# A change to a kernel

A Trainium2 kernel in raw Bass. Each change is traced through the code before it is run; then its result is given, and at the end why.

## The inputs

From the reference program:

~~~python
D_MODEL = 1024
BATCH = 1
SEQ = 1024
DEPTH = 1
DEC_BATCH = 8
DEC_SEQ = 4
PAST_LEN = 1024
PAGE_SIZE = 128
N_HEADS = 8
HEAD_DIM = 64
KV_HEADS = 4
ATT_WIDTH = N_HEADS * HEAD_DIM
IDX_HEADS = 8
IDX_DIM = 64
TOPK_MAX = 256
Q_BLOCK = 128
HG_HEADS = 4
HG_KDIM = 128
HG_VDIM = 128
HG_KWIDTH = HG_HEADS * HG_KDIM
HG_VWIDTH = HG_HEADS * HG_VDIM
HG_CHUNK = 64
D_FF = 2816
ROPE_THETA = 10000.0
NORM_EPS = 1e-6
_SEGMENTS = (ATT_WIDTH, KV_HEADS * HEAD_DIM, KV_HEADS * HEAD_DIM,
             IDX_HEADS * IDX_DIM, IDX_DIM, IDX_HEADS,
             HG_KWIDTH, HG_KWIDTH, HG_VWIDTH, HG_VWIDTH,
             D_MODEL, D_MODEL)
IN_COLS = sum(_SEGMENTS)
kernel_name = 'hybrid_dsa_hgrn2_macaron_step'
F32 = jnp.float32
~~~

The reference program's inputs, by name, type and shape:

~~~text
x_prompt: float32 [1, 1024, 1024]
x_sample: float32 [8, 4, 1024]
cache_k: float32 [1, 80, 128, 4, 64]
cache_v: float32 [1, 80, 128, 4, 64]
cache_idx_k: float32 [1, 80, 128, 64]
state_hgrn: float32 [1, 8, 4, 128, 128]
page_table: int32 [8, 8]
hg_lower_bound: float32 [2, 512]
ffn1_norm: float32 [1, 1024]
ffn1_w_gate: float32 [1, 1024, 2816]
ffn1_w_up: float32 [1, 1024, 2816]
ffn1_w_down: float32 [1, 2816, 1024]
mix_norm: float32 [1, 1024]
w_in: float32 [1, 1024, 5704]
q_norm: float32 [1, 64]
k_norm: float32 [1, 64]
hg_norm: float32 [1, 128]
w_branch_attn: float32 [1, 512, 1024]
w_branch_hgrn: float32 [1, 512, 1024]
w_out: float32 [1, 1024, 1024]
ffn2_norm: float32 [1, 1024]
ffn2_w_gate: float32 [1, 1024, 2816]
ffn2_w_up: float32 [1, 1024, 2816]
ffn2_w_down: float32 [1, 2816, 1024]
~~~

## The kernel

This version passes the check below. Parts that the changes do not touch are left out, as marked.

~~~python
import math
from contextlib import ExitStack
import numpy as np
import concourse.bass as bass
from concourse import mybir
from concourse.bass import DynSlice
F32 = mybir.dt.float32
F32R = mybir.dt.float32r
I32 = mybir.dt.int32
ACT = mybir.ActivationFunctionType
ALU = mybir.AluOpType
AX = mybir.AxisListType
P = 128
D = 1024
KD = D // P
SEQ = 1024
TILES = SEQ // P
TT = TILES + 1
DB, DT = 8, 4
NS = DB * DT
T = SEQ + NS
CH = 352
NCH = T // CH
TP = 1152
CHW = 384
CHUNK = [(0, 384), (384, 384), (768, 288)]
FF = 2816
NFF = FF // P
PAIRS = NFF // 2
EPS = 1e-6
UNIT = 1024
# ... lines 32 to 41 left out
        for sem in self.cleared:
# ... lines 43 to 50 left out
    def sem(self, name):
        self.sems.append(self.nc.alloc_semaphore(name=f"{self.tag}_{name}"))
        return self.sems[-1]
# ... lines 54 to 56 left out
        for sem in Scope.retired:
            pool.sem_clear(sem)
        self.cleared = list(Scope.retired)
def split_product(nc, out, w_hi, w_lo, x_hi, x_lo, first, last):
    nc.tensor.matmul(out, w_hi, x_hi, start=first, stop=False)
    nc.tensor.matmul(out, w_hi, x_lo, start=False, stop=False)
    return nc.tensor.matmul(out, w_lo, x_hi, start=False, stop=last)
RAW = 3
QS = 2 * NCH
OUTS_PER = NCH * KD
LOGS = "natural_log_exp_and_others"
def feed_forward(nc, tag, xT, hhi, hlo, gain, w_gate, w_up, w_down, ident, ones, x_in=None, gain_row=None, next_gain=None,
                 y_out=None, constants=None, x_out=None):
    HALF = KD // 2
    LAST = PAIRS - 1
    E0 = NCH if x_in is not None else 0
    with Scope(nc, tag) as s:
        raw = s.sb("raw", [P, RAW, UNIT])
        whi = s.sb("whi", [P, 6, UNIT], F32R)
        wlo = s.sb("wlo", [P, 6, UNIT], F32R)
        ahi = s.sb("ahi", [P, 2, TP], F32R)
        alo = s.sb("alo", [P, 2, TP], F32R)
        act_out = s.sb("silu", [P, 2, CHW])
        prod = s.sb("prod", [P, CHW])
        room = s.sb("room", [P, 12 * CHW])
        g = s.sb("gain", [P, KD])
        small = s.sb("small", [P, 4, TT])
        gu = s.ps("gu", [P, 2, 2, 512])
        dn = s.ps("dn", [P, 4, 512])
        rows = [room[:, n * D:(n + 1) * D] for n in range(3)]
        gain_rows = room[:, 3 * D:4 * D]
        junk = room[:, 4 * D:4 * D + D // 2].bitcast(mybir.dt.bfloat16)
        sq = room[:, 0:2 * CHW].rearrange("p (a b) -> p a b", a=2)
        full = room[:, 2 * CHW:10 * CHW].rearrange("p (a b) -> p a b", a=KD)
# ... lines 91 to 99 stand in the diff
        w_hi_done, w_lo_done = s.sem("w_hi_done"), s.sem("w_lo_done")
        gu_done, silu_done, prod_done = s.sem("gu_done"), s.sem("silu_done"), s.sem("prod_done")
        a_hi_done, a_lo_done = s.sem("a_hi_done"), s.sem("a_lo_done")
        down_done, down_added = s.sem("down_done"), s.sem("down_added")
        if x_in is not None:
            row_loaded = [s.sem(f"row_loaded{n}") for n in range(3)]
            row_squared, row_logged, row_rooted = s.sem("row_squared"), s.sem("row_logged"), s.sem("row_rooted")
            row_var_ready, row_scaled = s.sem("row_var_ready"), s.sem("row_scaled")
# ... lines 108 to 111 left out
        if y_out is not None:
# ... lines 113 to 119 left out
        def cols(c):
            return slice(CHUNK[c][0], CHUNK[c][0] + CHUNK[c][1])
        def size(c):
            return CHUNK[c][1]
        def width(n):
            return P if n < TILES else NS
        def tokens(n):
# ... lines 127 to 132 stand in the diff
        def _(sp):
            def load(i, u, wait=True):
                if wait:
                    sp.wait_ge(w_lo_done, 6 * i + u - RAW + 1)
                if u < 4:
                    src = (wg, wu)[u % 2][:, :, DynSlice((2 * i + u // 2) * P, P)]
                    dst = raw[:, u % RAW, :].rearrange("p (k f) -> p k f", k=KD)
                else:
                    src = wd[DynSlice(2 * i + u - 4, 1)].rearrange("a p n -> (a p) n")
                    dst = raw[:, u % RAW, :]
                sp.dma_start(dst, src).then_inc(raw_loaded[u % RAW], 16)
            if x_in is not None:
# ... lines 145 to 163 left out
                if next_gain is not None:
                    sp.dma_start(g[:, :], next_gain).then_inc(gain_in, 16)
# ... lines 166 to 176 left out
            if x_out is not None:
                for c in range(NCH):
                    sp.wait_ge(down_added, added_through(c))
                    sp.dma_start(x_out[:, :, cols(c)], xT[:, :, cols(c)]).then_inc(x_stored, 16)
                sp.wait_ge(x_stored, 16 * NCH)
            if y_out is not None:
# ... lines 183 to 191 left out
        def _(pool):
            s.clear_retired(pool)
            def lo(i, u):
                pool.wait_ge(w_hi_done, 6 * i + u + 1)
                nc.gpsimd.tensor_tensor(wlo[:, u, :], raw[:, u % RAW, :], whi[:, u, :], ALU.subtract).then_inc(w_lo_done, 1)
            pool.wait_ge(w_lo_done, 4)
            lo(0, 4)
            lo(0, 5)
            for u in range(4):
                lo(1, u)
            with pool.Fori(1, LAST) as i:
                lo(i, 4)
                lo(i, 5)
                for u in range(4):
# ... lines 206 to 211 stand in the diff
                act.wait_ge(row_loaded[n % 3], 16 * (n // 3) + 16)
                w = width(n)
                nc.scalar.activation(junk[0:w, :], rows[n % 3][0:w, :], ACT.Square, accum_out=sumsq[0:w, n:n + 1]
                                     ).then_inc(row_squared, 1)
            def row_inverse_root(n):
                w = width(n)
                act.wait_ge(row_var_ready, n + 1)
                nc.scalar.activation(row_root[0:w, n:n + 1], row_var[0:w, n:n + 1], ACT.Ln).then_inc(row_logged, 1)
                act.wait_ge(row_logged, n + 1)
                nc.scalar.activation(row_root[0:w, n:n + 1], row_root[0:w, n:n + 1], ACT.Exp, scale=-0.5
                                     ).then_inc(row_rooted, 1)
            def keep_x_low(n):
                act.wait_ge(x_turned, 2 * n + 1)
                nc.scalar.activation(xT[:, 0:HALF, tokens(n)], dn[:, 0, :].rearrange("p (a b) -> p a b", b=P)[:, :, 0:width(n)],
                                     ACT.Copy).then_inc(x_low_kept, 1)
            def keep_y_hi(n):
                for h in range(2):
                    act.wait_ge(y_turned, 2 * n + h + 1)
                    nc.scalar.activation(hhi[:, h * HALF:(h + 1) * HALF, tokens(n)], dn[:, 2 + h, :].rearrange(
# ... lines 231 to 241 stand in the diff
                act.wait_ge(var_ready, e - E0 + 1)
                if e > E0:
                    act.wait_ge(scaled, 2 * (e - E0))
                nc.scalar.activation(root[:, 0:w], var[:, 0:w], ACT.Ln).then_inc(logged, 1)
                act.wait_ge(logged, e - E0 + 1)
                nc.scalar.activation(root[:, 0:w], root[:, 0:w], ACT.Exp, scale=-0.5).then_inc(rooted, 1)
# ... lines 248 to 254 stand in the diff
                    nc.scalar.activation(hhi[:, k, cols(c)], full[:, k, 0:size(c)], ACT.Copy).then_inc(h_hi_done, 1)
            def hi(i, u):
                if u < 4:
                    if not isinstance(i, int) or i:
                        act.wait_ge(gu_done, QS * i)
                elif not isinstance(i, int) or i:
                    act.wait_ge(down_done, OUTS_PER * i)
                act.wait_ge(raw_loaded[u % RAW], 32 * i + 16 * (u // RAW) + 16)
                nc.scalar.activation(whi[:, u, :], raw[:, u % RAW, :], ACT.Copy).then_inc(w_hi_done, 1)
            def silu(i, q):
                act.wait_ge(gu_done, QS * i + q + 1)
                w = size(q // 2)
                nc.scalar.activation(act_out[:, q % 2, 0:w], gu[:, q % 2, 0, 0:w], ACT.Silu).then_inc(silu_done, 1)
            nc.scalar.preload_act_table_set(LOGS)
            if x_in is not None:
# ... lines 270 to 298 left out
            else:
# ... lines 300 to 302 left out
                square(1)
                hi(0, 1)
                h_hi(0)
# ... lines 306 to 308 left out
                square(2)
                h_hi(1)
                inverse_root(2)
                silu(0, 0)
                h_hi(2)
                silu(0, 1)
                hi(0, 4)
                hi(0, 5)
            for q in range(2, QS):
                silu(0, q)
            for u in range(4):
                hi(1, u)
            with act.Fori(1, LAST) as i:
                hi(i, 4)
                hi(i, 5)
                for q in range(QS):
                    silu(i, q)
                for u in range(4):
# ... lines 327 to 343 stand in the diff
                for n in range(TT):
                    act.wait_ge(high_turned, n + 1)
                    if n >= 2:
                        act.wait_ge(row_stored[n % 2], 16 * (n // 2))
                    nc.scalar.activation(rows_out[n % 2][0:width(n), HALF * P:D], gu[0:width(n), n % 2, 1, :], ACT.Copy
                                         ).then_inc(high_kept, 1)
        @block.vector
        def _(dve):
# ... lines 352 to 356 left out
            def newton(r, v, t):
                done(nc.vector.tensor_tensor(t, r, r, ALU.mult))
                done(nc.vector.tensor_tensor(t, t, v, ALU.mult))
                done(nc.vector.tensor_scalar(t, t, -0.5, 1.5, ALU.mult, ALU.add))
                done(nc.vector.tensor_tensor(r, r, t, ALU.mult))
            def row_variance(n):
                w = width(n)
                dve.wait_ge(row_squared, n + 1)
                nc.vector.tensor_scalar(row_var[0:w, n:n + 1], sumsq[0:w, n:n + 1], 1.0 / D, EPS, ALU.mult, ALU.add
                                        ).then_inc(row_var_ready, 1)
            def keep_x_high(n):
                dve.wait_ge(x_turned, 2 * n + 2)
                nc.vector.tensor_copy(xT[:, HALF:KD, tokens(n)], dn[:, 1, :].rearrange("p (a b) -> p a b", b=P)[:, :, 0:width(n)]
# ... lines 370 to 381 left out
            def keep_y_lo(n):
                for h in range(2):
                    k = slice(h * HALF, (h + 1) * HALF)
                    dve.wait_ge(y_hi_kept, 2 * n + h + 1)
                    nc.vector.tensor_tensor(hlo[:, k, tokens(n)], dn[:, 2 + h, :].rearrange("p (a b) -> p a b", b=P)[
                        :, :, 0:width(n)], hhi[:, k, tokens(n)], ALU.subtract).then_inc(y_lo_kept, 1)
            def lo(u):
                dve.wait_ge(w_hi_done, u + 1)
# ... lines 390 to 398 stand in the diff
                                        ).then_inc(var_ready, 1)
            def refine(e):
                w = size(e % NCH)
                dve.wait_ge(rooted, e - E0 + 1)
# ... lines 403 to 409 stand in the diff
                if e > E0 and k % HALF == 0:
                    dve.wait_ge(h_lo_done, 2 * (e - E0) + k // HALF - 1)
                m = nc.vector.scalar_tensor_tensor(full[:, k, 0:size(c)], xT[:, k, cols(c)], g[:, k:k + 1],
                                                   root[:, 0:size(c)], ALU.mult, ALU.mult)
                if k % HALF == HALF - 1:
                    m.then_inc(scaled, 1)
            def h_lo(e, h):
                c = e % NCH
                k = slice(h * HALF, (h + 1) * HALF)
                dve.wait_ge(h_hi_done, 2 * (e - E0) + h + 1)
                nc.vector.tensor_tensor(hlo[:, k, cols(c)], full[:, k, 0:size(c)], hhi[:, k, cols(c)], ALU.subtract
                                        ).then_inc(h_lo_done, 1)
            def normalise(e):
                refine(e)
                for k in range(KD):
                    scale(e, k)
                h_lo(e, 0)
                h_lo(e, 1)
            def product(i, q):
                c, b = q // 2, q % 2
                w = size(c)
                dve.wait_ge(silu_done, QS * i + q + 1)
                if not isinstance(i, int) or i or q:
                    dve.wait_ge(a_lo_done, QS * i + q)
                nc.vector.tensor_tensor(prod[:, 0:w], act_out[:, b, 0:w], gu[:, b, 1, 0:w], ALU.mult).then_inc(prod_done, 1)
                dve.wait_ge(prod_done, QS * i + q + 1)
                if not isinstance(i, int) or i:
                    dve.wait_ge(down_done, OUTS_PER * i)
                nc.vector.tensor_copy(ahi[:, b, cols(c)], prod[:, 0:w]).then_inc(a_hi_done, 1)
                dve.wait_ge(a_hi_done, QS * i + q + 1)
                nc.vector.tensor_tensor(alo[:, b, cols(c)], prod[:, 0:w], ahi[:, b, cols(c)], ALU.subtract
                                        ).then_inc(a_lo_done, 1)
            def add_down(i, j):
# ... lines 443 to 449 stand in the diff
                for n in range(3):
                    row_in(n)
                    if n:
                        keep_y_lo(n - 1)
                lo(0)
                lo(1)
                keep_y_lo(2)
# ... lines 457 to 462 left out
                for q in range(2):
                    product(0, q)
# ... lines 465 to 468 left out
            else:
                variance(0)
                lo(0)
                dve.wait_ge(gain_in, 16)
                refine(0)
                for k in range(KD):
                    scale(0, k)
                lo(1)
                h_lo(0, 0)
                h_lo(0, 1)
                variance(1)
                lo(2)
                lo(3)
                normalise(1)
                variance(2)
                product(0, 0)
                normalise(2)
                product(0, 1)
            for q in range(2, QS):
                product(0, q)
            for j in range(OUTS_PER):
                add_down(0, j)
            with dve.Fori(1, LAST) as i:
                for q in range(QS):
# ... lines 493 to 516 stand in the diff
                n = 0
                for c in range(NCH):
                    for k in range(KD):
                        add_down(LAST, c * KD + k)
                        if c and k == 1 or c == NCH - 1 and k == KD - 1:
                            while n < tiles_within(c - 1 if k == 1 else c):
                                dve.wait_ge(low_turned, n + 1)
                                if n >= 2:
                                    dve.wait_ge(row_stored[n % 2], 16 * (n // 2))
                                nc.vector.tensor_copy(rows_out[n % 2][0:width(n), 0:HALF * P], gu[0:width(n), n % 2, 0, :]
# ... lines 527 to 529 left out
        def _(pe):
            def turn_x(n):
                w = width(n)
                pe.wait_ge(row_loaded[n % 3], 16 * (n // 3) + 16)
                for h in range(2):
                    if n:
                        pe.wait_ge((x_low_kept, x_high_kept)[h], n)
                    for k in range(HALF):
                        m = nc.tensor.transpose(dn[:, h, k * P:k * P + w], rows[n % 3][0:w, (4 * h + k) * P:(4 * h + k + 1) * P],
                                                ident[0:w, 0:w])
                    m.then_inc(x_turned, 1)
            def turn_y(n):
                w = width(n)
                pe.wait_ge(row_scaled, n + 1)
                for h in range(2):
                    if n:
                        pe.wait_ge(y_lo_kept, 2 * n - 1 + h)
                    for k in range(HALF):
                        m = nc.tensor.transpose(dn[:, 2 + h, k * P:k * P + w],
                                                rows[n % 3][0:w, (4 * h + k) * P:(4 * h + k + 1) * P], ident[0:w, 0:w])
                    m.then_inc(y_turned, 1)
            def turn_back(n):
                pe.wait_ge(down_added, added_through(next(c for c in range(NCH) if n < tiles_within(c))))
                w = width(n)
                for h in range(2):
                    if n >= 2:
                        pe.wait_ge((low_kept, high_kept)[h], n - 1)
                    else:
                        pe.wait_ge(prod_done, QS * PAIRS)
                    for k in range(HALF):
                        m = nc.tensor.transpose(gu[0:w, n % 2, h, k * P:(k + 1) * P],
                                                xT[:, 4 * h + k, n * P:n * P + w], ident[:, :])
# ... lines 562 to 572 stand in the diff
                    pe.wait_ge(squared, KD * (e - E0) + k + 1)
                    nc.tensor.matmul(out, ones[:, :], sq[:, k % 2, 0:w], start=(k == 0), stop=(k == KD - 1)
                                     ).then_inc(summed, 1)
            def gate_up(i, q, between=None):
                c, b = q // 2, q % 2
                if c == 0:
                    pe.wait_ge(w_lo_done, 6 * i + 2 * b + 2)
                if not isinstance(i, int) or QS * i + q >= 2:
                    pe.wait_ge(prod_done, QS * i + q - 1)
                for m in range(2):
                    u = 2 * b + m
                    for k in range(KD):
                        if isinstance(i, int) and i == 0 and b == 0 and m == 0 and k % HALF == 0:
                            if x_in is not None:
                                pe.wait_ge(y_lo_kept, 2 * tiles_within(c) - 1 + k // HALF)
                            else:
                                pe.wait_ge(h_lo_done, 2 * c + 1 + k // HALF)
                        w = slice(k * P, (k + 1) * P)
                        last = split_product(nc, gu[:, b, m, 0:size(c)], whi[:, u, w], wlo[:, u, w], hhi[:, k, cols(c)],
                                             hlo[:, k, cols(c)], k == 0, k == KD - 1)
                        if between and k % HALF == HALF - 1 and (m, k) != (1, KD - 1):
                            between(4 * q + 2 * m + k // HALF)
                last.then_inc(gu_done, 1)
                if between:
                    between(4 * q + 3)
            def down(i, j):
                c, k = j // KD, j % KD
                if j == 0:
                    pe.wait_ge(w_lo_done, 6 * i + 6)
# ... lines 602 to 611 stand in the diff
                n = 3 + slot // 4 * 2 + slot % 2
                if slot % 4 < 2:
                    turn_x(n)
                else:
                    turn_y(n)
            if x_in is not None:
                pe.wait_ge(ident_in, 16)
# ... lines 619 to 624 left out
                for q in range(3):
                    gate_up(0, q, rows_between)
            else:
                for e in range(NCH):
                    sums(e)
                for q in range(3):
                    gate_up(0, q)
            for q in range(3, QS):
                gate_up(0, q)
            for j in range(OUTS_PER):
                down(0, j)
            with pe.Fori(1, LAST) as i:
                for q in range(QS):
# ... lines 638 to 655 stand in the diff
                    down(LAST, j)
                    c = j // KD
                    if c and j % KD == 1 or j == OUTS_PER - 1:
                        while n < tiles_within(c - 1 if j < OUTS_PER - 1 else c):
                            turn_back(n)
                            n += 1
HD = 64
HEADS, KV = 8, 4
CW = 256
# ... lines 665 to 671 left out
WS = 4
KI_COLS = HD + HEADS
def newton_rsqrt(nc, done, root, var, tmp):
    done(nc.vector.tensor_tensor(tmp, root, root, ALU.mult))
    done(nc.vector.tensor_tensor(tmp, tmp, var, ALU.mult))
    done(nc.vector.tensor_scalar(tmp, tmp, -0.5, 1.5, ALU.mult, ALU.add))
    done(nc.vector.tensor_tensor(root, root, tmp, ALU.mult))
def token_projections(nc, hhi, hlo, w_in, q_gain, k_gain, cos, sin, ident, qT_d, kT_d, qiT_d, kiT_d, wi_d, hv_d,
# ... lines 680 to 683 left out
    with Scope(nc, "tok") as s:
        raw = s.sb("raw", [P, 2, KD, CW])
        whi = s.sb("whi", [P, WS, KD, CW], F32R)
        wlo = s.sb("wlo", [P, WS, KD, CW], F32R)
        taken = s.sb("taken", [P, 4, CW])
        sq = s.sb("sq", [P, 2, CW])
# ... lines 690 to 705 left out
        w_hi_done, w_lo_done = s.sem("w_hi_done"), s.sem("w_lo_done")
# ... lines 707 to 731 left out
        def _(sp):
            def load(c):
                if c >= 2:
                    sp.wait_ge(w_lo_done, c - 1)
                w, at = width(c), CHUNKS[c][1]
                sp.dma_start(raw[:, c % 2, :, 0:w], wv[:, :, at:at + w]).then_inc(w_loaded[c % 2], 16)
# ... lines 738 to 787 left out
        def _(pool):
            s.clear_retired(pool)
            for c in range(NC):
                w = width(c)
                pool.wait_ge(w_hi_done, c + 1)
                nc.gpsimd.tensor_tensor(wlo[:, c % WS, :, 0:w], raw[:, c % 2, :, 0:w], whi[:, c % WS, :, 0:w],
                                        ALU.subtract).then_inc(w_lo_done, 1)
        @block.tensor
        def _(pe):
# ... lines 797 to 806 left out
            for m in range(M):
                c, n = STEPS[m]
                w = width(c)
                if n == 0:
                    pe.wait_ge(w_lo_done, c + 1)
# ... lines 812 to 824 left out
        def _(act):
            def hi(c):
# ... lines 827 to 830 left out
                nc.scalar.activation(whi[:, c % WS, :, 0:w], raw[:, c % 2, :, 0:w], ACT.Copy).then_inc(w_hi_done, 1)
# ... lines 832 to 847 left out
            for m in range(M):
# ... lines 849 to 854 left out
                if normed(m):
                    act.wait_ge(take_done, m + 1)
                    nc.scalar.activation(sq[:, m % 2, :], taken[:, m % 4, :], ACT.Square).then_inc(sq_done, 1)
# ... lines 858 to 865 left out
        def _(dve):
# ... lines 867 to 882 left out
            for m in range(M):
# ... lines 884 to 919 left out
                else:
# ... lines 921 to 927 left out
                    nc.vector.tensor_tensor(o, a, b, ALU.add).then_inc(out_done, 1)
# ... lines 929 to 943 left out
def index_scores(nc, scores, qiT_d, kiT_d, wi_d, pages, pages_in, same_token, new_floor, ident):
    with Scope(nc, "idx") as s:
# ... lines 946 to 1005 left out
        def _(pool):
# ... lines 1007 to 1009 left out
            for b in range(DB):
                for x in range(2):
                    cols = slice(x * 512, (x + 1) * 512)
# ... lines 1013 to 1017 left out
                    nc.gpsimd.tensor_copy(past_lo[HD:P, b % 2, cols], past_lo[0:HD, b % 2, cols]).then_inc(lo_raised, 1)
# ... lines 1019 to 1029 left out
        def _(pe):
# ... lines 1031 to 1043 left out
            for b in range(DB):
# ... lines 1045 to 1048 left out
                for half in range(2):
                    r = slice(half * HD, (half + 1) * HD)
                    q_h, q_l = wide_hi[r, b * P:(b + 1) * P], wide_lo[r, b * P:(b + 1) * P]
                    for x in range(2):
                        cols = slice(x * 512, (x + 1) * 512)
                        split_product(nc, big[:, (3 * half + x) * 512:(3 * half + x + 1) * 512], q_h, q_l,
                                      past_hi[r, b % 2, cols], past_lo[r, b % 2, cols], b == 0, b == DB - 1)
                    cols = slice(SEQ + DT * b, SEQ + DT * (b + 1))
# ... lines 1057 to 1087 left out
        def _(act):
# ... lines 1089 to 1092 left out
            for b in range(DB):
                for x in range(2):
                    cols = slice(x * 512, (x + 1) * 512)
# ... lines 1096 to 1098 left out
                    nc.scalar.activation(past_hi[0:HD, b % 2, cols], turned[0:HD, x, :], ACT.Copy).then_inc(past_hi_done, 1)
                for x in range(2):
                    cols = slice(x * 512, (x + 1) * 512)
# ... lines 1102 to 1107 left out
            for half in range(2):
                nc.scalar.activation(relus[:, half, 0:SW], big[:, half * 1536:half * 1536 + SW], ACT.Relu,
                                     scale=HD ** -0.5).then_inc(sample_relu, 1)
# ... lines 1111 to 1125 left out
        def _(dve):
# ... lines 1127 to 1134 left out
            for b in range(DB):
                for x in range(2):
                    cols = slice(x * 512, (x + 1) * 512)
# ... lines 1138 to 1165 left out
def select_keys_and_project(nc, scores, masks, hhi, hlo, w_in, feat_d, table, pages, pages_in, cache_k):
    with Scope(nc, "sel") as s:
        raw = s.sb("raw", [P, 2, UNIT], align=512)
        whi = s.sb("whi", [P, 2, UNIT], F32R)
        wlo = s.sb("wlo", [P, 2, UNIT], F32R)
# ... lines 1171 to 1184 left out
        w_hi_done, w_lo_done = s.sem("w_hi_done"), s.sem("w_lo_done")
# ... lines 1186 to 1205 left out
        def _(sp):
            def body(n, i, pair, first):
                kind, col, _, at = SECTIONS[n]
                for u in range(2):
                    if not first:
                        sp.wait_ge(w_lo_done, 2 * pair + u - 1)
# ... lines 1212 to 1221 left out
        def _(pool):
            s.clear_retired(pool)
            def body(n, i, pair, first):
                for u in range(2):
                    pool.wait_ge(w_hi_done, 2 * pair + u + 1)
                    nc.gpsimd.tensor_tensor(wlo[:, u, :], raw[:, u, :], whi[:, u, :], ALU.subtract).then_inc(w_lo_done, 1)
            sections(pool, body)
        @block.tensor
        def _(pe):
            def body(n, i, pair, first):
                for u in range(2):
                    pe.wait_ge(w_lo_done, 2 * pair + u + 1)
                    for c in range(NCH):
                        cols, w_c = slice(CHUNK[c][0], CHUNK[c][0] + CHUNK[c][1]), CHUNK[c][1]
# ... lines 1236 to 1244 left out
        def _(act):
            def hi(u, pair):
                act.wait_ge(w_loaded[u], 16 * pair + 16)
                nc.scalar.activation(whi[:, u, :], raw[:, u, :], ACT.Copy).then_inc(w_hi_done, 1)
            def body(n, i, pair, first, last=False):
                kind, _, _, at = SECTIONS[n]
                for u in range(2):
# ... lines 1252 to 1254 left out
                    for c in range(NCH):
                        cols, w_c = slice(CHUNK[c][0], CHUNK[c][0] + CHUNK[c][1]), CHUNK[c][1]
# ... lines 1257 to 1261 left out
                        nc.scalar.activation(stage[:, u, 0, cols], proj[:, u, c, 0:w_c], func).then_inc(proj_read, 1)
# ... lines 1263 to 1277 left out
        def _(dve):
            steps = [0]
            def count_all(r):
                for x in range(SLABS):
# ... lines 1282 to 1285 left out
                    nc.vector.tensor_scalar(flags[:, 0:n], scores[:, x, 0:n], thr[:, x:x + 1].bitcast(F32), None,
                                            ALU.is_ge, ALU.add, accum_out=count[:, x:x + 1]).then_inc(passes, 1)
                dve.wait_ge(passes, SLABS * (r + 1))
            def done(ins, at=None):
                ins.then_inc(step, 1)
                steps[0] += 1
                dve.wait_ge(step, steps[0] if at is None else at)
# ... lines 1293 to 1322 left out
def attention(nc, mixed_d, masks, pages, first_pages_in, table, qT_d, kT_d, v_prompt, v_sample, cache_k, cache_v, causal, own,
# ... lines 1324 to 1326 left out
    with Scope(nc, "att") as s:
# ... lines 1328 to 1378 left out
        SCALE = HD ** -0.5
# ... lines 1380 to 1591 left out
        def _(act):
# ... lines 1593 to 1609 left out
            for a in range(len(steps) + 5):
                if a < len(steps):
# ... lines 1612 to 1620 left out
                    nc.scalar.activation(probs[:, a % 3, 0:n], logits[:, a % 2, 0:n], ACT.Exp, bias=bias[:, a % 2:a % 2 + 1],
                                         scale=SCALE, accum_out=mass[:, t % 2, h:h + 1]).then_inc(exp_done, 1)
# ... lines 1623 to 1643 left out
        def _(dve):
# ... lines 1645 to 1656 left out
            for G in range(2):
                nc.vector.tensor_tensor_reduce(logits[:, G, :], masks[:, SLABS - 1, :], big[:, 1536 * G:1536 * G + SW], 1.0,
                                               FLOOR, ALU.add, ALU.max, top[:, G:G + 1]).then_inc(s_logits, 1)
# ... lines 1660 to 1679 left out
            for a in range(len(steps) + 5):
# ... lines 1681 to 1695 left out
                if a < len(steps):
# ... lines 1697 to 1704 left out
                    nc.vector.tensor_tensor_reduce(logits[:, a % 2, 0:n], m, big[:, a % 2 * 1024:a % 2 * 1024 + n], 1.0,
                                                   FLOOR, ALU.add, ALU.max, top[:, a % 2:a % 2 + 1]).then_inc(masked, 1)
# ... lines 1707 to 1720 left out
UW = SEQ // 2 + NS
def recurrence(nc, mixed_d, feat_d, hv_d, state_in, state_prompt, state_sample, bound, hg_gain, resets, level_masks, owner,
               ident, ones, xT, x_d, x_in, w_raw, load_first):
    with Scope(nc, "hg") as s:
# ... lines 1725 to 1745 left out
        sq = s.sb("sq", [P, UW])
# ... lines 1747 to 1783 left out
        squared, summed, var_ready, logged, rooted, multiplied, factor_ready, root_ready, normed, rec_ready = (
            s.sem("squared"), s.sem("summed"), s.sem("var_ready"), s.sem("logged"), s.sem("rooted"), s.sem("multiplied"),
# ... lines 1786 to 1820 left out
        def _(sp):
# ... lines 1822 to 1860 left out
            def unit(h, u, after, before):
# ... lines 1862 to 1865 left out
                if before:
                    store(*before, waited=after is not None)
# ... lines 1868 to 1885 left out
        def _(pool):
# ... lines 1887 to 1893 left out
            def refine(h, u):
                V, w = 2 * h + u, WIDTH[u]
                pool.wait_ge(factor_ready, V + 1)
                nc.gpsimd.tensor_tensor(root[:, 0:w], root[:, 0:w], tmp[:, 0:w], ALU.mult).then_inc(root_ready, 1)
# ... lines 1898 to 1918 left out
        def _(act):
# ... lines 1920 to 1923 left out
            def logs(h, u):
# ... lines 1925 to 1928 left out
                nc.scalar.activation(kL[:, NL - 1, COLS[u]], kL[:, NL - 1, COLS[u]], ACT.Copy,
                                     scale=omlb[:, DynSlice(h, 1)]).then_inc(k_ready, 1)
# ... lines 1931 to 1967 left out
            def square(h, u):
                V, w = 2 * h + u, WIDTH[u]
                act.wait_ge(o_kept, chunks_through(h, u))
                wait(act, root_ready, V)
                nc.scalar.activation(sq[:, 0:w], oT[:, COLS[u]], ACT.Square).then_inc(squared, 1)
            def inverse_root(h, u):
                V, w = 2 * h + u, WIDTH[u]
                act.wait_ge(var_ready, V + 1)
# ... lines 1976 to 1978 left out
                nc.scalar.activation(root[:, 0:w], root[:, 0:w], ACT.Exp, scale=-0.5).then_inc(rooted, 1)
# ... lines 1980 to 2021 left out
        def _(dve):
# ... lines 2023 to 2029 left out
            nc.vector.tensor_tensor(lsum[:, :], lexp[:, 0, :], lexp[:, 1, :], ALU.add).then_inc(bound_step, 1)
# ... lines 2031 to 2035 left out
            nc.vector.tensor_scalar(omlb[:, :], lb[:, :], -1.0, 1.0, ALU.mult, ALU.add).then_inc(bound_ready, 1)
            dve.wait_ge(bound_ready, 2)
            def forget(h, u):
                dve.wait_ge(f_loaded[u], 16 * h + 16)
                nc.vector.tensor_scalar(f[:, COLS[u]], f[:, COLS[u]], omlb[:, DynSlice(h, 1)], lb[:, DynSlice(h, 1)],
                                        ALU.mult, ALU.add).then_inc(f_ready, 1)
# ... lines 2042 to 2053 left out
            def distances(h, u, passes):
                U = 2 * h + u
                lo = COLS[u].start
                for n in passes:
# ... lines 2058 to 2070 left out
                    else:
# ... lines 2072 to 2077 left out
                        last = nc.vector.tensor_tensor(half(kL[:, n - 1, x], n, 0), half(kk[:, x], n, 0), at, ALU.add)
# ... lines 2079 to 2093 left out
            def chunk(h, n):
# ... lines 2095 to 2105 left out
                if n < TILES:
                    nc.vector.tensor_tensor(kept[:, 0:4, :], kept[:, 0:4, :], kept[:, 4:8, :], ALU.add).then_inc(folded, 1)
                    dve.wait_ge(folded, F + 1)
                    nc.vector.tensor_tensor(kept[:, 0:2, :], kept[:, 0:2, :], kept[:, 2:4, :], ALU.add).then_inc(folded, 1)
                    dve.wait_ge(folded, F + 2)
                    wait(dve, o_done, TT * h + max(n - 1, 0))
                    nc.vector.tensor_tensor(attn[:, n % 2, :], kept[:, 0, :], kept[:, 1, :], ALU.add).then_inc(attn_done, 1)
                else:
                    wait(dve, o_done, TT * h + max(n - 1, 0))
                    nc.vector.tensor_reduce(attn[0:w, n % 2, 0:w], kept[0:w, lv:NL, 0:w].rearrange("p l t -> p t l"), AX.X,
                                            ALU.add).then_inc(attn_done, 1)
                if n < TILES:
# ... lines 2118 to 2122 left out
                    if n:
                        nc.vector.scalar_tensor_tensor(S[:, n % 2, :], S[:, (n + 1) % 2, :], eG[:, n * P + P - 1:n * P + P],
                                                       st_ps[:, 0:P], ALU.mult, ALU.add).then_inc(S_ready, 1)
# ... lines 2126 to 2146 left out
            def variance(h, u):
                V, w = 2 * h + u, WIDTH[u]
                dve.wait_ge(summed, V + 1)
                wait(dve, multiplied, 2 * V)
                if u == 0:
                    v, total = var[:, 0:w], sum_ps[:, 0, 0:w]
                else:
                    v, total = var[:, 0:w].rearrange("p (c t) -> p c t", c=2), sum_ps[:, :, 0:w // 2]
                nc.vector.tensor_scalar(v, total, 1.0 / P, EPS, ALU.mult, ALU.add).then_inc(var_ready, 1)
            def factor(h, u):
                V, w = 2 * h + u, WIDTH[u]
                dve.wait_ge(multiplied, 2 * V + 2)
                nc.vector.tensor_scalar(tmp[:, 0:w], tmp[:, 0:w], -0.5, 1.5, ALU.mult, ALU.add).then_inc(factor_ready, 1)
# ... lines 2160 to 2201 left out
        def _(pe):
# ... lines 2203 to 2248 left out
            def sums(h, u):
                V, w = 2 * h + u, WIDTH[u]
                pe.wait_ge(squared, V + 1)
                wait(pe, var_ready, V)
                for x in range(u + 1):
                    c = w // (u + 1)
                    last = nc.tensor.matmul(sum_ps[:, x, 0:c], ones[:, :], sq[:, x * c:(x + 1) * c], start=True, stop=True)
                last.then_inc(summed, 1)
# ... lines 2257 to 2287 left out
def merge(nc, xT, x_in, mixed_d, feat_d, w_attn, w_hgrn, w_out, raw, w_loaded):
    RING = 3
    with Scope(nc, "merge") as s:
# ... lines 2291 to 2294 left out
        whi = s.sb("whi", [P, 2, UNIT], F32R)
        wlo = s.sb("wlo", [P, 2, UNIT], F32R)
# ... lines 2297 to 2304 left out
        w_hi_done, w_lo_done = s.sem("w_hi_done"), s.sem("w_lo_done")
        mult_done = s.sem("mult_done")
        ps_done, gated, summed, m_hi_done, m_lo_done = (s.sem("ps_done"), s.sem("gated"), s.sem("summed"),
# ... lines 2308 to 2349 left out
        def _(pool):
            s.clear_retired(pool)
            def body(kind, i, pair, first):
                for u in range(2):
                    if first:
                        continue
                    pool.wait_ge(w_lo_done, 2 * pair + u - 1)
# ... lines 2357 to 2363 left out
        def _(act):
            def hi(u):
                nc.scalar.activation(whi[:, u, :], raw[:, u, :], ACT.Copy).then_inc(w_hi_done, 1)
# ... lines 2367 to 2387 left out
        def _(dve):
            def lo(u, pair):
                dve.wait_ge(w_hi_done, 2 * pair + u + 1)
                nc.vector.tensor_tensor(wlo[:, u, :], raw[:, u, :], whi[:, u, :], ALU.subtract).then_inc(w_lo_done, 1)
# ... lines 2392 to 2408 left out
            def add(i, u, c):
# ... lines 2410 to 2412 left out
                nc.vector.tensor_tensor(x, x, out_ps[:, y % 3, 0:CH], ALU.add).then_inc(out_added, 1)
# ... lines 2414 to 2448 left out
        def _(pe):
            def body(kind, i, pair, first):
                for u in range(2):
                    pe.wait_ge(w_lo_done, 2 * pair + u + 1)
                    for c in range(NCH):
                        y = 3 * u + c
                        cols = slice(c * CH, (c + 1) * CH)
# ... lines 2456 to 2485 left out
def build(nc, a, o):
# ... lines 2487 to 2494 left out
    with Scope(nc, "core") as s:
        ident = s.sb("ident", [P, P])
        ones = s.sb("ones", [P, P])
# ... lines 2498 to 2528 left out
        with Scope(nc, "rear") as rear:
# ... lines 2530 to 2544 left out
            feed_forward(nc, "ff2", xT, hhi, hlo, a["ffn2_norm"], a["ffn2_w_gate"], a["ffn2_w_up"], a["ffn2_w_down"], ident,
                         ones, y_out=(o["y_prompt"], o["y_sample"]))
# ... lines 2547 to 2599 left out
~~~

## The check

Each version is built for the chip and then run in the instruction-level simulator with its race detector on. The run must end, and the outputs must be finite and agree with the reference within bounds. A version can fail by a data race, a semaphore race, a deadlock, NaN or inf, wrong values, a read of memory that it has not written, or a refusal by the build. The simulator fills memory that was never written with NaN and refuses most reads of bytes that still belong to an earlier tile.

## Change 1, to the kernel above

~~~diff
--- before.py
+++ after.py
@@ -91,9 +91,10 @@
         var = room[:, 10 * CHW:11 * CHW]
         root = room[:, 11 * CHW:12 * CHW]
         rows_out = [room[:, n * D:(n + 1) * D] for n in range(2)]
+        total_sq = raw[:, 0, 0:CHW]
         sumsq, row_var, row_root, row_tmp = (small[:, n, :] for n in range(4))
         gain_in = s.sem("gain_in")
-        squared, summed, var_ready = s.sem("squared"), s.sem("summed"), s.sem("var_ready")
+        squared, summed, var_ready, gathered = s.sem("squared"), s.sem("summed"), s.sem("var_ready"), s.sem("gathered")
         logged, rooted, step, scaled = s.sem("logged"), s.sem("rooted"), s.sem("step"), s.sem("scaled")
         h_hi_done, h_lo_done = s.sem("h_hi_done"), s.sem("h_lo_done")
         raw_loaded = [s.sem(f"raw_loaded{n}") for n in range(RAW)]
@@ -127,6 +128,8 @@
             return slice(n * P, n * P + width(n))
         def tiles_within(c):
             return (CHUNK[c][0] + CHUNK[c][1]) // P if c < NCH - 1 else TT
+        def bank(i, j):
+            return j % 3 if next_gain is not None and isinstance(i, int) and i == LAST else j % 4
         def added_through(c):
             return OUTS_PER * LAST + KD * (c + 1)
         @block.sync
@@ -206,6 +209,19 @@
                     lo(i + 1, u)
             lo(LAST, 4)
             lo(LAST, 5)
+            if next_gain is not None:
+                pool.wait_ge(w_lo_done, 6 * PAIRS)
+                for e in range(NCH):
+                    acc = total_sq[:, 0:size(e)]
+                    for k in range(1, KD):
+                        pool.wait_ge(squared, KD * e + k + 1)
+                        if k == 1:
+                            if e:
+                                pool.wait_ge(summed, e)
+                            nc.gpsimd.tensor_tensor(acc, sq[:, 0, 0:size(e)], sq[:, 1, 0:size(e)], ALU.add).then_inc(gathered, 1)
+                        else:
+                            pool.wait_ge(gathered, (KD - 1) * e + k - 1)
+                            nc.gpsimd.tensor_tensor(acc, acc, sq[:, k % 2, 0:size(e)], ALU.add).then_inc(gathered, 1)
         @block.scalar
         def _(act):
             def row_square(n):
@@ -231,11 +247,17 @@
                         "p (a b) -> p a b", b=P)[:, :, 0:width(n)], ACT.Copy).then_inc(y_hi_kept, 1)
             def square(e):
                 c = e % NCH
-                if e >= NCH:
-                    act.wait_ge(down_added, added_through(c))
                 for k in range(KD):
-                    if KD * (e - E0) + k >= 2:
-                        act.wait_ge(summed, KD * (e - E0) + k - 1)
+                    if e >= NCH:
+                        act.wait_ge(down_added, added_through(c) - KD + k + 1)
+                    if e < NCH:
+                        if KD * e + k >= 2:
+                            act.wait_ge(summed, KD * e + k - 1)
+                    else:
+                        if k >= 2:
+                            act.wait_ge(gathered, (KD - 1) * (e - E0) + max(k - 2, 1))
+                        elif e > E0:
+                            act.wait_ge(gathered, (KD - 1) * (e - E0))
                     nc.scalar.activation(sq[:, k % 2, 0:size(c)], xT[:, k, cols(c)], ACT.Square).then_inc(squared, 1)
             def inverse_root(e):
                 w = size(e % NCH)
@@ -248,7 +270,7 @@
             def h_hi(e):
                 c = e % NCH
                 if e >= NCH:
-                    act.wait_ge(gu_done, QS * PAIRS)
+                    act.wait_ge(gu_done, QS * LAST + 2 * c + 2)
                 for h in range(2):
                     act.wait_ge(scaled, 2 * (e - E0) + h + 1)
                     k = slice(h * HALF, (h + 1) * HALF)
@@ -327,17 +349,24 @@
                     hi(i + 1, u)
             hi(LAST, 4)
             hi(LAST, 5)
-            for q in range(QS):
-                silu(LAST, q)
-            if next_gain is not None:
+            if next_gain is None:
+                for q in range(QS):
+                    silu(LAST, q)
+            else:
+                for q in range(3):
+                    silu(LAST, q)
+                square(NCH)
+                silu(LAST, 3)
+                silu(LAST, 4)
                 nc.scalar.preload_act_table_set(LOGS)
-                square(NCH)
                 inverse_root(NCH)
                 square(NCH + 1)
                 h_hi(NCH)
+                silu(LAST, 5)
+                nc.scalar.preload_act_table_set(LOGS)
                 inverse_root(NCH + 1)
+                h_hi(NCH + 1)
                 square(NCH + 2)
-                h_hi(NCH + 1)
                 inverse_root(NCH + 2)
                 h_hi(NCH + 2)
             if y_out is not None:
@@ -390,9 +419,9 @@
                 nc.vector.tensor_tensor(wlo[:, u, :], raw[:, u % RAW, :], whi[:, u, :], ALU.subtract).then_inc(w_lo_done, 1)
             def total(e):
                 w = size(e % NCH)
-                return dn[:, 2 + e % 2, 0:w] if e < NCH else gu[:, e % 2, 0, 0:w]
+                return dn[:, 2 + e % 2, 0:w] if e < NCH else dn[:, 3, 0:w]
             def variance(e):
-                dve.wait_ge(summed, KD * (e - E0 + 1))
+                dve.wait_ge(summed, KD * (e - E0 + 1) if e < NCH else e - E0 + 1)
                 if e > E0:
                     dve.wait_ge(rooted, e - E0)
                 nc.vector.tensor_scalar(var[:, 0:size(e % NCH)], total(e), 1.0 / D, EPS, ALU.mult, ALU.add
@@ -403,7 +432,7 @@
                 if e == NCH - 1:
                     dve.wait_ge(a_lo_done, 1)
                 elif e >= NCH:
-                    dve.wait_ge(a_lo_done, QS * PAIRS)
+                    dve.wait_ge(a_lo_done, QS * LAST + (5 if e == NCH else QS))
                 newton(root[:, 0:w], var[:, 0:w], prod[:, 0:w])
             def scale(e, k):
                 c = e % NCH
@@ -443,7 +472,7 @@
                 c, k = j // KD, j % KD
                 dve.wait_ge(down_done, OUTS_PER * i + j + 1)
                 x = xT[:, k, cols(c)]
-                nc.vector.scalar_tensor_tensor(x, dn[:, j % 4, 0:size(c)], 0.5, x, ALU.mult, ALU.add).then_inc(down_added, 1)
+                nc.vector.scalar_tensor_tensor(x, dn[:, bank(i, j), 0:size(c)], 0.5, x, ALU.mult, ALU.add).then_inc(down_added, 1)
             if x_in is not None:
                 nc.vector.memset(ones[:, :], 1.0).then_inc(ones_set, 1)
                 dve.wait_ge(gain_in, 16)
@@ -493,24 +522,41 @@
                     product(i, q)
                 for j in range(OUTS_PER):
                     add_down(i, j)
-            for q in range(QS):
-                product(LAST, q)
-            if next_gain is not None:
+            if next_gain is None:
+                for q in range(QS):
+                    product(LAST, q)
+            else:
                 e = NCH
-                for j in range(2 * KD):
+                for q in range(3):
+                    product(LAST, q)
+                for j in range(KD):
                     add_down(LAST, j)
+                product(LAST, 3)
+                product(LAST, 4)
                 dve.wait_ge(gain_in, 32 if x_in is not None else 16)
                 variance(e)
-                add_down(LAST, 2 * KD)
-                refine(e)
-                for k in range(KD):
-                    if k < KD - 1:
-                        add_down(LAST, 2 * KD + 1 + k)
+                for j in range(KD, 2 * KD):
+                    add_down(LAST, j)
+                    if j == KD + 1:
+                        refine(e)
+                    if j >= KD + 4:
+                        scale(e, j - KD - 4)
+                product(LAST, 5)
+                for k in range(HALF, KD):
                     scale(e, k)
+                variance(e + 1)
                 h_lo(e, 0)
                 h_lo(e, 1)
-                variance(e + 1)
-                normalise(e + 1)
+                for j in range(2 * KD, 3 * KD):
+                    add_down(LAST, j)
+                    if j == 2 * KD + 1:
+                        refine(e + 1)
+                    if j >= 2 * KD + 2:
+                        scale(e + 1, j - 2 * KD - 2)
+                scale(e + 1, KD - 2)
+                scale(e + 1, KD - 1)
+                h_lo(e + 1, 0)
+                h_lo(e + 1, 1)
                 variance(e + 2)
                 normalise(e + 2)
             if y_out is not None:
@@ -562,11 +608,13 @@
                     m.then_inc((low_turned, high_turned)[h], 1)
             def sums(e):
                 w = size(e % NCH)
-                if e < NCH:
-                    out = dn[:, 2 + e % 2, 0:w]
-                else:
-                    out = gu[:, e % 2, 0, 0:w]
-                    pe.wait_ge(prod_done, QS * PAIRS)
+                if e >= NCH:
+                    pe.wait_ge(gathered, (KD - 1) * (e - E0 + 1))
+                    if e > E0:
+                        pe.wait_ge(var_ready, e - E0)
+                    nc.tensor.matmul(dn[:, 3, 0:w], ones[:, :], total_sq[:, 0:w], start=True, stop=True).then_inc(summed, 1)
+                    return
+                out = dn[:, 2 + e % 2, 0:w]
                 if e % NCH >= 2:
                     pe.wait_ge(var_ready, e - E0 - 1)
                 for k in range(KD):
@@ -602,10 +650,13 @@
                 if k == 0:
                     pe.wait_ge(a_lo_done, QS * i + 2 * c + 2)
                 if not isinstance(i, int) or OUTS_PER * i + j >= 4:
-                    pe.wait_ge(down_added, OUTS_PER * i + j - 3)
+                    if bank(i, j) == j % 4 and bank(i, 3) == 3:
+                        pe.wait_ge(down_added, OUTS_PER * i + j - 3)
+                    else:
+                        pe.wait_ge(down_added, OUTS_PER * i + max(j - 2, 0))
                 w = slice(k * P, (k + 1) * P)
                 for b in range(2):
-                    last = split_product(nc, dn[:, j % 4, 0:size(c)], whi[:, 4 + b, w], wlo[:, 4 + b, w], ahi[:, b, cols(c)],
+                    last = split_product(nc, dn[:, bank(i, j), 0:size(c)], whi[:, 4 + b, w], wlo[:, 4 + b, w], ahi[:, b, cols(c)],
                                          alo[:, b, cols(c)], b == 0, b == 1)
                 last.then_inc(down_done, 1)
             def rows_between(slot):
@@ -638,18 +689,25 @@
                     gate_up(i, q)
                 for j in range(OUTS_PER):
                     down(i, j)
-            for q in range(QS):
-                gate_up(LAST, q)
-            if next_gain is not None:
-                e = NCH
+            if next_gain is None:
+                for q in range(QS):
+                    gate_up(LAST, q)
+            else:
                 pe.wait_ge(ones_set, 1)
-                for j in range(OUTS_PER):
+                for q in range(3):
+                    gate_up(LAST, q)
+                for j in range(KD):
                     down(LAST, j)
-                    if j == KD + 4:
-                        sums(e)
-                    if j == 2 * KD + 5:
-                        sums(e + 1)
-                sums(e + 2)
+                gate_up(LAST, 3)
+                gate_up(LAST, 4)
+                sums(NCH)
+                for j in range(KD, 2 * KD):
+                    down(LAST, j)
+                gate_up(LAST, 5)
+                sums(NCH + 1)
+                for j in range(2 * KD, 3 * KD):
+                    down(LAST, j)
+                sums(NCH + 2)
             if y_out is not None:
                 n = 0
                 for j in range(OUTS_PER):
~~~

### Trace

1. Hunks in order.
   - `total_sq` aliases `raw[:, 0, 0:CHW]`; new semaphore `gathered`.
   - `bank(i, j)`: `j % 3` in the LAST pair with `next_gain`, else `j % 4`.
   - Pool gathers eight squares per chunk into `total_sq`.
   - `square` waits per k on `down_added`, and on `gathered` for late e.
   - `h_hi` waits `gu_done` per chunk.
   - ACT order of the last pair changes, with `silu` calls between norm work.
   - `total` and `variance` use dn bank 3 and one `summed` per chunk; `refine` waits a smaller `a_lo_done`; `add_down` uses `bank`.
   - DVE order of the last pair changes.
   - `sums` becomes one matmul on `total_sq`; `down` uses `bank` and a new wait; PE order changes.

   Constants: KD=8, NCH=3, QS=6, OUTS_PER=24, PAIRS=11, LAST=10, HALF=4. The call that passes both `x_in` and `next_gain` is in left-out lines; the row-stage semaphores and the gain wait of 32 fit it, so E0=3 there.

2. `total_sq` over `raw`. Is slot 0 still needed? Pool first does `pool.wait_ge(w_lo_done, 6 * PAIRS)`, that is 66. Each subtraction reads raw after `w_hi_done`, so at 66 both readers of every unit have finished. `total_sq` is 384 fp32 columns inside a 1024-column unit. Both Pool inputs and its output are SBUF, which suits GpSimd.

3. Pool counts. For e=0: k=1 waits squared 2 and makes gathered 1; k=2 waits squared 3 and gathered 1; k=7 waits squared 8 and gathered 6, making 7. For e=1, k=1 waits squared 10 and summed 1, so the previous matmul has read `total_sq` before it is overwritten. All operands are written: squares 0 and 1 are complete before the first add.

4. Is a square slot overwritten too early? `square` at k=2 and k=3 waits gathered 1, which marks both slots read. At k=4 it waits 2, when k=2's slot 0 is read; at k=7 it waits 5, when k=5's slot 1 is read. For the next e, k=0 and 1 wait 7. The data wait at c=0, k=0 is 240+8-8+0+1 = 241, exactly `add_down(LAST, 0)`; c=2, k=7 gives 264. These close.

5. Banks. `down(LAST, 0..2)` waits `down_added` 240, so all earlier pairs' outputs are read. `down(LAST, 3)` goes to bank 0 and waits 241; j=23 goes to bank 2 and waits 261, after add j=20. Inside the Fori, `i` is no int, so `bank(i, 3) == 3` keeps the old wait. Bank 3 is first written by `sums(NCH)` after gathered 7, which implies squared 8 and `down_added` 248, past the last DVE read of the loop. The next `sums` waits `var_ready` 1. No collision here.

6. `refine(NCH)` uses `prod` as temporary. It waits `a_lo_done` 65, that is products 0 to 4 of the last pair, which DVE has issued by then. `h_hi(NCH)` overwrites hhi chunk 0 after `gu_done` 62, that is `gate_up(LAST, 0)` and `(LAST, 1)`, the two that read that chunk. Chunk 1 waits 64 and chunk 2 waits 66. All match.

7. Do the queues advance together? Opening part.
   - PE: `gate_up` 0, 1, 2 with waits `prod_done` 59, 60, 61; then `down` 0..7 after `a_lo_done` 62.
   - ACT: silu 0, 1, 2, then `square(NCH)` with 241..248.
   - DVE: products 0, 1, 2, then adds 0..7.

   PE's `gate_up` 3 and 4 need `prod_done` 62 and 63, both supplied. `sums(NCH)` needs gathered 7, which needs only adds 0..7. ACT then does silu 3 and 4, DVE products 3 and 4, and `variance(NCH)` receives summed 1.

8. Middle part. PE `down` 8 waits `a_lo_done` 64, met by product 3. ACT `inverse_root(NCH)` waits `var_ready` 1 and produces rooted 1. DVE adds 8 and 9, runs `refine`, adds 10 and 11, and at j=12..15 runs `scale(e, 0)` to `scale(e, 3)`. `scale` has `if k % HALF == HALF - 1: m.then_inc(scaled, 1)`, so scaled reaches 1. ACT's `square(NCH + 1)` waits 249..256, all supplied by these adds, and Pool gathers them. PE issues `gate_up(LAST, 5)`, whose `prod_done` wait is 64 (product 3), so gu_done reaches 66.

9. Next instructions. ACT is at `h_hi(NCH)`: the loop `act.wait_ge(scaled, 2 * (e - E0) + h + 1)` asks 1 at h=0 and 2 at h=1. Who brings scaled to 2? Only `scale(e, 7)`. DVE issues it in `for k in range(HALF, KD)`, which stands after `product(LAST, 5)`.

   `product(LAST, 5)` begins with `dve.wait_ge(silu_done, QS * i + q + 1)` = 66. After silu 4 of the last pair, silu_done is 65. The 66th increment comes from `silu(LAST, 5)`, which ACT has placed after `h_hi(NCH)`.

10. Can anything break that cycle? The h=1 wait is in the ACT queue ahead of `silu(LAST, 5)`. The Trainium skill (PSUM page) calls the ScalarE and VectorE queues strict FIFO, so neither steps over its blocked instruction. `row_scaled` is a separate semaphore, and `scaled` begins at 0 with E0=3. With E0=0 the same relative counts of `scaled` would hold. ACT waits for scaled 2, DVE for silu_done 66, each behind the other.

11. Rest, briefly. PE passes `sums(NCH + 1)` on gathered 14, then stops at `down(LAST, 16)`, which needs `a_lo_done` 66 from product 5. Pool stops at squared 18. SP's later stores cannot help. The remaining chunk counts are consistent but never reached.

12. Weighing. The new buffer, bank and gather waits all close, and no race or unwritten read turned up ahead of the stall. The ACT/DVE cycle holds on every schedule. The forecast is a deadlock in the first feed-forward's last pair, between `h_hi(NCH)` on ACT and `product(LAST, 5)` on DVE.

Verdict before the run: it deadlocks (chance of passing: 3 in 100).

### Result

The version deadlocked.

~~~text
DeadlockException: Deadlock detected!
simulate(): machine quiescent with 9 timeline(s) still parked — deadlock:
  Core 0: ACT waits for DVE, DVE waits for ACT.
  The program has branches, so an instruction said to be still to come may never run.
  Core 0: ACT is stuck at I-543 (Activation, kernel.py:277): ff1_scaled (Sem117) is 1 and must be >= 2. DVE I-1121 (TensorScalarPtr, kernel.py:441) would add 1, but comes 8 instructions after I-1111, where DVE is stuck; 4 more instructions would add to it.
  Core 0: DVE is stuck at I-1111 (EventSemaphore, just before kernel.py:463): ff1_silu_done (Sem126) is 65 and must be >= 66. ACT I-545 (Activation, kernel.py:289) would add 1, but comes 2 instructions after I-543, where ACT is stuck.
  Core 0: PL is stuck at I-236 (EventSemaphore, just before kernel.py:221): ff1_squared (Sem110) is 16 and must be >= 18. ACT I-559 (Activation, kernel.py:261) would add 1, but comes 11 instructions after I-543, where ACT is stuck; 7 more instructions would add to it.
  Core 0: SP is stuck at I-135 (DMACopy, kernel.py:183): ff1_down_added (Sem131) is 256 and must be >= 264. DVE I-1130 (TensorScalarPtr, kernel.py:475) would add 1, but comes 13 instructions after I-1111, where DVE is stuck; 7 more instructions would add to it.
  Core 0: PE is stuck at I-2816 (EventSemaphore, jus
~~~

## Trying a fix

Steps 9 and 10 found it: `ff1_scaled` 1 of 2 holds ACT I-543, and `ff1_silu_done` 65 of 66 holds DVE I-1111. `silu(LAST, 5)` must precede `h_hi(NCH)`; this swap keeps DVE's planned order. The message is cut at PE.

~~~diff
--- before.py
+++ after.py
@@ -362,6 +362,6 @@
                 inverse_root(NCH)
                 square(NCH + 1)
+                silu(LAST, 5)
                 h_hi(NCH)
-                silu(LAST, 5)
                 nc.scalar.preload_act_table_set(LOGS)
                 inverse_root(NCH + 1)
~~~

`silu(LAST, 5)` now needs only `gu_done` 66, which PE reaches after `down` 8 to 15; those need adds that DVE issues before `product(LAST, 5)`. That product then runs, scales 4 to 7 bring `scaled` to 2, and `h_hi(NCH)` passes. `act_out` slot 1 is free, since `gate_up(LAST, 5)` waited for `prod_done` 64. The remaining risk is a race or wrong value in the tail never reached before; its counts close on paper, so a pass is likely. Chance of passing: 89 in 100.

The patched version passed the check.

The run confirms that the order closes in the simulator; the patched version was not run on a chip. The swap cures the cycle and leaves DVE's order alone. It gives up one overlap: both halves of `h_hi(NCH)`, the first of which needs `scaled` 1, now stand behind `silu(LAST, 5)`. The sentence before the run that `silu(LAST, 5)` must precede `h_hi(NCH)` is therefore too strict: with DVE's order kept, it need only precede the wait for `scaled` 2 of the second half. Issuing that silu between the two halves would keep the overlap, but no run tested this.

## Why change 1 failed

The rule: a wait must not stand in its engine's queue ahead of an instruction that the expected increment depends on. It comes from the code's counts and each engine's instruction order. Before the change, ACT issued every `silu(LAST, q)` ahead of its norm work, and DVE every product. The Trainium skill's PSUM page gives both queues as strict FIFO, so a chip would hang as well (not run).

The trace in hindsight. Steps 9 and 10 decided it, and the message prints the counts that they derived. Step 11's Pool stop at squared 18 is also confirmed; its PE stop at `a_lo_done` 66 follows from the code, but the message is cut off there.

E0 = 3 in step 1 rested on a left-out call; the value of `ff1_scaled` agrees with it. The patched version keeps the buffer, bank and gather scheme of steps 2 to 6, and the simulator raised nothing against it there. That settles nothing about the chip.

To carry over. When work is interleaved across engines, list their queues side by side and check, for every wait, that its increment does not depend, directly or through waits on other engines, on an instruction later in the waiting engine's own queue; check every value that is waited for of a counter that rises in parts, such as `scaled`.
